# A change to a kernel

A Trainium2 kernel in raw Bass. Each change is traced through the code before it is run; then its result is given, and at the end why.

## The inputs

From the reference program:

~~~python
D_MODEL = 1024
BATCH = 1
SEQ = 512
DEPTH = 2
CTX_LEN = 256
GRID_W = 64
HEAD_DIM = 64
N_GROUPS = 4
GROUP_HEADS = D_MODEL // (N_GROUPS * HEAD_DIM)
GW = GROUP_HEADS * HEAD_DIM
D_MIX = N_GROUPS * GW
DIFF_HALF = HEAD_DIM // 2
Q_BLOCK = 128
ROPE_BASE = 10000.0
DECAY_LORA = 64
ICLR_LORA = 64
GATE_LORA = 128
RWKV_GN_EPS = 64e-5
RWKV_COLS = 3 * GW + 2 * DECAY_LORA + 2 * ICLR_LORA + GATE_LORA
GDN_CONV = 3
GDN_CHUNK = 64
GDN_COLS = 4 * GW + 4 * GROUP_HEADS
WIN_H = 8
WIN_W = 16
ATTN_COLS = 3 * GW
IN_COLS = ATTN_COLS + RWKV_COLS + GDN_COLS + ATTN_COLS
PEER_HEADS = 8
PEER_KEYS = 128
PEER_EXPERTS = PEER_KEYS * PEER_KEYS
PEER_QDIM = 256
PEER_HALF = PEER_QDIM // 2
PEER_TOPK = 16
PEER_BLOCK = 128
DN_ALPHA = (2 * DEPTH) ** 0.25
DN_BETA = (8 * DEPTH) ** -0.25
LN_EPS = 1e-5
kernel_name = 'hybrid_diffusion_parallel_groups_peer'
F32 = jnp.float32
~~~

The reference program's inputs, by name, type and shape:

~~~text
x: float32 [1, 512, 1024]
c: float32 [1, 1024]
ctx: float32 [1, 256, 1024]
c_ctx: float32 [1024]
w_ada: float32 [2, 1024, 6144]
b_ada: float32 [2, 6144]
w_in: float32 [2, 1024, 3728]
w_out: float32 [2, 1024, 1024]
ln_mix_g: float32 [2, 1024]
ln_mix_b: float32 [2, 1024]
ln_ffn_g: float32 [2, 1024]
ln_ffn_b: float32 [2, 1024]
diff_lam: float32 [2, 4, 32]
diff_norm_g: float32 [2, 64]
rwkv_mu: float32 [2, 2, 1152]
rwkv_w0: float32 [2, 2, 256]
rwkv_w2: float32 [2, 2, 64, 256]
rwkv_a0: float32 [2, 2, 256]
rwkv_a2: float32 [2, 2, 64, 256]
rwkv_g2: float32 [2, 128, 256]
rwkv_kk: float32 [2, 256]
rwkv_ka: float32 [2, 256]
rwkv_rk: float32 [2, 4, 64]
rwkv_ln_g: float32 [2, 256]
rwkv_ln_b: float32 [2, 256]
gdn_conv: float32 [2, 3, 768]
gdn_a_log: float32 [2, 2, 4]
gdn_dt_bias: float32 [2, 2, 4]
gdn_norm_g: float32 [2, 64]
nat_rpb: float32 [2, 4, 15, 31]
peer_wq: float32 [2, 1024, 2048]
peer_keys: float32 [2, 8, 2, 128, 128]
peer_u: float32 [2, 16384, 1024]
peer_v: float32 [2, 16384, 1024]
~~~

## The kernel

This version passes the check below. Parts that the changes do not touch are left out, as marked.

~~~python
from contextlib import ExitStack, contextmanager
import numpy as np
import concourse.bass as bass
import concourse.mybir as mybir
F32 = mybir.dt.float32
U32 = mybir.dt.uint32
ALU = mybir.AluOpType
ACT = mybir.ActivationFunctionType
X = mybir.AxisListType.X
P = 128
D = 1024
SEQ = 512
CTX = 256
TOK = CTX + SEQ
TILES = TOK // P
CTX_TILES = CTX // P
DEPTH = 2
GRID_W = 64
HD = 64
HEADS = 4
# ... lines 21 to 36 left out
C = 64
# ... lines 38 to 40 left out
PH, PK, TOPK = 8, 128, 16
EXPERTS = PK * PK
SLOTS = PH * TOPK
ALPHA = (2 * DEPTH) ** 0.25
# ... lines 45 to 67 left out
    for part, pos in ((0, t // GRID_W), (1, t % GRID_W)):
        ang = pos.astype(np.float32)[:, None] * inv
        for half in (0, 1):
# ... lines 71 to 93 left out
def stage(nc, *names, pool_dmas=False):
    with ExitStack() as es:
        sems = [es.enter_context(nc.semaphore(n)) for n in names]
# ... lines 97 to 119 left out
    def link(ins):
        count[0] += 1
        ins.then_inc(sem, 1)
        eng.wait_ge(sem, count[0])
        return ins
# ... lines 125 to 127 left out
def over_rows(row, *shape):
    return row.unsqueeze(0).to_broadcast([P] + list(row.shape))
# ... lines 130 to 141 left out
    act.activation(spare, x, ACT.Square, bias=mv[:, 1:2], accum_out=mv[:, 2:3]).then_inc(squared, 1)
# ... lines 143 to 166 left out
        ps = es.enter_context(psum(nc, 0, "ada_ps", [P, rounds, 512]))
# ... lines 168 to 228 left out
        ps = es.enter_context(psum(nc, l, "qk_ps", [P, 2, 2, 4, P]))
        pairs = lambda x: x.rearrange("p (h g two e) -> p h g two e", h=8, two=2, e=8)
# ... lines 231 to 297 left out
def attend_stage(nc, l, t, s, b, consts):
    tiles = list(range(CTX_TILES, TILES)) + (list(range(CTX_TILES)) if l + 1 < DEPTH else [])
    pairs = [(i, h) for i in tiles for h in range(HEADS)]
    NX, NT = len(pairs), len(tiles)
# ... lines 302 to 305 left out
    BATCHES = ((0, NT - 2), (NT - 2, NT)) if NT > 4 else ((0, NT - 1), (NT - 1, NT))
# ... lines 307 to 318 left out
        ps = es.enter_context(psum(nc, l, "at_ps", [P, 8, 512]))
# ... lines 320 to 598 left out
AS_ROWS = ({1: 0, 2: 1, 4: 2}, {5: 0, 6: 1})
# ... lines 600 to 609 left out
    first, end = col, col + wide
# ... lines 611 to 640 left out
    parts, at = {}, 0
# ... lines 642 to 651 left out
def inflow_stage(nc, l, t, s, opening, consts):
    W, V = RWKV_COLS, GDN_QKV
    ND = 2 * HEADS
# ... lines 655 to 668 left out
        last = 1 if i < CTX_TILES else min(i + 1, TILES - 1)
        return max([order_of[r] for r in products if jobs[r][0] == "scan" and jobs[r][1] <= last], default=-1)
    with ExitStack() as es:
# ... lines 672 to 688 left out
        x8, cols, cols_b = sb("x8", [P, 16, ND]), sb("cols", [P, 2, ND]), sb("cols_b", [P, 2, ND])
        gout, turn_gout, gpost = sb("gout", [P, 2, 2, 2, 2, HD]), sb("turn_gout", [P, 2, 2 * HEADS, TURNED[1] * HALF_HD]), sb("gpost", [P, 2, GW])
        ps = es.enter_context(psum(nc, l, "pp_ps", [P, 8, 512]))
# ... lines 692 to 702 left out
        with stage(nc, *names, pool_dmas=True) as (block, *sems):
# ... lines 704 to 728 left out
            def _(sp):
# ... lines 730 to 739 left out
                def load_weights(n):
                    if n >= 2:
                        sp.wait_ge(ring_done, last_of[load_before(n)] + 1)
                    col, wide = loads[n]
                    sp.dma_start(w[places[n]][:, :, 0:wide], wv[:, :, col:col + wide]).then_inc(w_in[places[n]], 16)
                def load_tile(i):
                    last = needed(i)
# ... lines 747 to 752 left out
                    rows = lambda shift: slice(p_row(i) + shift, p_row(i) + shift + P)
# ... lines 754 to 816 left out
            def _(pe):
                def turn(r):
                    i, half = jobs[r][1:]
# ... lines 820 to 880 left out
            def _(act):
# ... lines 882 to 885 left out
                def keep(r):
                    act.wait_ge(ring_done, r + 1)
                    if jobs[r][0] == "norm":
                        i, half = jobs[r][1:]
                        if half == 0 and i == first_of[kind_of(i)]:
                            act.wait_ge((mod0_in, mod1_in)[kind_of(i)], 32)
                        for k in range(4 * half, 4 * half + 4):
                            by = mod[:, kind_of(i), :, k:k + 1]
# ... lines 894 to 897 left out
                    col, wide = chunk_of(jobs[r])
# ... lines 899 to 972 left out
            def _(v):
# ... lines 974 to 981 left out
                def prepare(i):
# ... lines 983 to 1052 left out
                    for d in range(2):
# ... lines 1054 to 1056 left out
                        last = v.tensor_tensor(to_turn(turn_out, d, 3), halves_of(e_in[:, d]), halves_of(r), ALU.mult)
# ... lines 1058 to 1068 left out
                    for d in range(2):
# ... lines 1070 to 1075 left out
                        for n, (src, by) in ((5, (gk, egap)), (6, (gval, beta))):
                            last = v.tensor_tensor(as_rows(gout, d, AS_ROWS[1][n]), heads_of(src), heads_bc(by[:, hs]), ALU.mult)
# ... lines 1078 to 1098 left out
def load_scans(eng, s, i, dst, landed):
    for k in range(2):
        for d in range(2):
            src = s["scan"][k, d].rearrange("c t g -> (c t) g")[i * P + (0 if d == 0 else 8 * C):i * P + (0 if d == 0 else 8 * C) + P, :]
# ... lines 1103 to 1136 left out
def chunk_stage(nc, l, t, s, wq, w_first, lent, consts):
    first = mix_tiles(l)[0]
# ... lines 1139 to 1143 left out
    with ExitStack() as es:
# ... lines 1145 to 1153 left out
        at = [sb(f"at{k}", [P, N4, C]) for k in range(2)]
# ... lines 1155 to 1163 left out
        ps = es.enter_context(psum(nc, l, "ch_ps", [P, 8, 2, N4, C]))
        G_BANKS, B_BANK, S_BANK, O_BANK = (0, 1, 2), (3, 4), (5, 6), 7
        half = lambda x, b: x[b * C:(b + 1) * C]
# ... lines 1167 to 1177 left out
        with stage(nc, *names, *[f"nat_in{u}" for u in range(SLOTS_IN)]) as (block, *sems):
# ... lines 1179 to 1202 left out
            def _(sp):
# ... lines 1204 to 1223 left out
                def load_first():
# ... lines 1225 to 1232 left out
                    last = 3 if first < CTX_TILES else used
# ... lines 1234 to 1282 left out
            def _(pe):
                of = lambda x: lambda n, b: half(x, b)[:, n, :]
                natural = lambda c, k, q: lambda n, b: half(by_rows(c, k, q), b)[:, n // 2, n % 2, :]
                rows = lambda c, k, q: lambda n, b: half(tp[k][c % 3], b)[:, n, q, :]
# ... lines 1287 to 1485 left out
            def _(v):
# ... lines 1487 to 1529 left out
                def mask_last(c):
                    v.wait_ge(g_done, 2 * c + 2)
                    for j in range(2):
                        ins = v.tensor_tensor(by_pair(rkb[c % 3][:, j]), by_pair(ps[:, G_BANKS[2], j]), over_pairs(near[:, 1]), ALU.mult)
# ... lines 1534 to 1631 left out
def outflow_stage(nc, l, t, s, b, w_first, w_rest, wq, lent, consts):
    tiles = mix_tiles(l)
    first_row = first_rows(lent)
    NT = len(tiles)
    changes = lambda j: j > 0 and (tiles[j] < CTX_TILES) != (tiles[j - 1] < CTX_TILES)
    loads = lambda j: 1 + sum(changes(x) for x in range(1, j + 1))
    with ExitStack() as es:
        sb = lambda n, sh: es.enter_context(sbuf(nc, l, "mx_" + n, sh))
        g, bb, gate = sb("g", [P, D]), sb("b", [P, D]), lent[:, 1, 2 * D:3 * D]
# ... lines 1641 to 1647 left out
        spare = b["sc"][:].rearrange("p a b -> p (a b)")[:, 0:D]
        ps = es.enter_context(psum(nc, l, "mx_ps", [P, 8, 512]))
# ... lines 1650 to 1653 left out
        with stage(nc, *names, *ROUTE_SEMS) as (block, *sems):
# ... lines 1655 to 1660 left out
            def _(sp):
# ... lines 1662 to 1675 left out
                def load_gate(j):
                    if j == 0 or changes(j):
                        if j:
                            sp.wait_ge(z_ready, j)
                        sp.dma_start(gate[:], over_rows(s["mods"][l][kind_of(tiles[j]), 2 * D:3 * D])).then_inc(gate_in, 16)
# ... lines 1681 to 1881 left out
    return pool.indirect_dma_start(dst, None, table, bass.IndirectOffsetOnAxis(ap=index, axis=0))
def top16(v, link, src, spare, vals, inds):
    link(v.max(vals[:, 0:8], src))
    link(v.max_index(inds[:, 0:8], vals[:, 0:8], src))
    link(v.match_replace(out=spare, in_to_replace=vals[:, 0:8], in_values=src, imm_value=-3e38))
    link(v.max(vals[:, 8:16], spare))
    link(v.max_index(inds[:, 8:16], vals[:, 8:16], spare))
ROUTE_SEMS = ["tb_in", "mod_in", "mod_free", "var_ready", "std_ready", "tb_ready", "tr_done", "tbT_ready", "q_done", "q_ready",
# ... lines 1890 to 1895 stand in the diff
    b = {"keys": sb("keys", [P, PH * 2 * PK]), "tb": [sb(f"tb{u}", [P, D]) for u in range(2)], "mod": sb("mod", [P, 2, D]),
         "slot": [sb(f"slot{u}", [P, SLOTS], U32) for u in range(2)], "gates": [sb(f"gates{u}", [P, SLOTS]) for u in range(2)],
         "iota": sb("iota", [P, TOPK]), "tbT": sb("tbT", [P, KT, P]), "qT": sb("qT", [P, 2, 4, P]), "sc": sb("sc", [P, NS, PK]),
         "sc2": sb("sc2", [P, TOPK * TOPK]), "stats": sb("stats", [P, 2, 6]), "mv": sb("mv", [P, 8]),
         "top": sb("top", [P, NS, TOPK]), "topi": sb("topi", [P, NS, TOPK], U32), "topf": sb("topf", [P, NS, TOPK]),
         "best": sb("best", [P, PH, TOPK]), "pos": sb("pos", [P, PH, TOPK], U32),
# ... lines 1902 to 1907 stand in the diff
def route_turn(pe, r, p):
    b, q, ps, n = r["b"], r["q"], r["ps"], p - r["first"]
# ... lines 1910 to 1912 left out
    for h in range(2):
# ... lines 1914 to 1916 left out
        tr.then_inc(q["tr_done"], 1)
def route_query(pe, r, p, hp):
    b, q, ps, n, banks = r["b"], r["q"], r["ps"], p - r["first"], r["q_banks"]
# ... lines 1920 to 1925 left out
        mm = pe.matmul(ps[:, banks[g % len(banks)], x * P:(x + 1) * P], r["wq"][:, k, hp * P:(hp + 1) * P], r["tbT"](p)[:, k, :], start=(k == 0), stop=(k == KT - 1))
# ... lines 1927 to 1932 left out
    b, q, ps, n, banks = r["b"], r["q"], r["ps"], p - r["first"], r["s_banks"]
# ... lines 1934 to 1938 left out
        mm = pe.matmul(ps[:, banks[g % len(banks)], x * P:(x + 1) * P], b["qT"][:, g % 2, x, :], b["keys"][:, hp * PK:(hp + 1) * PK], start=True, stop=True)
# ... lines 1940 to 1944 left out
def route_turned(act, r, p, h):
    b, q, n = r["b"], r["q"], p - r["first"]
    act.wait_ge(q["tr_done"], 2 * n + h + 1)
    act.activation(r["tbT"](p)[:, 4 * h:4 * h + 4, :], r["ps"][:, r["tr_banks"][h]].rearrange("p (k n) -> p k n", k=4), ACT.Copy).then_inc(q["tbT_ready"], 1)
def route_keep_queries(act, r, p, g):
# ... lines 1950 to 1953 left out
    act.activation(b["qT"][:, g % 2].rearrange("p k n -> p (k n)"), r["ps"][:, banks[g % len(banks)]], ACT.Copy).then_inc(q["q_ready"], 1)
def route_keep_scores(act, r, p, g):
# ... lines 1956 to 1959 left out
    act.activation(b["sc"][:, 4 * g:4 * g + 4, :].rearrange("p k n -> p (k n)"), r["ps"][:, banks[g % len(banks)]], ACT.Copy).then_inc(q["s_ready"], 1)
def route_exps(act, r, p, heads=slice(0, PH), ready="gap_ready", done="exp_ready", n=None):
    b, q = r["b"], r["q"]
    act.wait_ge(q[ready], p - r["first"] + 1 if n is None else n)
    act.activation(b["ex"][:, heads], b["best"][:, heads], ACT.Exp).then_inc(q[done], 1)
# ... lines 1965 to 1969 left out
def route_norm_last(v, link, r, p):
# ... lines 1971 to 1977 left out
    v.sem_inc(q["tb_ready"], 1)
    v.sem_inc(q["mod_free"], 1)
def route_search(v, link, r, hp):
    b = r["b"]
    top16(v, link, b["sc"][:, hp, :], b["sc2"][:, 0:PK], b["top"][:, hp, :], b["topi"][:, hp, :])
def route_pair(v, link, r, hs):
# ... lines 1984 to 2002 stand in the diff
    nh = hs.stop - hs.start
    cand, posf = b["cand"], b["posf"]
    eq = cand[:, hs].rearrange("p h k n -> p (h k) n")
    flat = lambda z: z.rearrange("p h k -> p (h k)")
    if step == 0:
        link(v.tensor_tensor(eq, flat(posf[:, x, hs]).unsqueeze(2).to_broadcast([P, nh * TOPK, TOPK]),
                             b["iota"][:].unsqueeze(1).to_broadcast([P, nh * TOPK, TOPK]), ALU.is_equal))
    elif step == 1:
        halves = b["topf"][:].rearrange("p (h two) k -> p h two k", two=2)[:, hs, x]
# ... lines 2012 to 2014 left out
def route_finish(v, link, r, p, hs, slot_ready, exp_ready, n):
    b = r["b"]
    i0, i1, ex, r8 = [b[x] for x in ("i0", "i1", "ex", "r8")]
    cols = slice(hs.start * TOPK, hs.stop * TOPK)
# ... lines 2019 to 2021 left out
    v.sem_inc(slot_ready, 1)
# ... lines 2023 to 2028 left out
    q, m, hs = r["q"], p - r["first"], slice(0, PH)
# ... lines 2030 to 2044 left out
def route_part_step(v, link, r, hs, n, scores_kept, slot_ready, exps):
    q, nh = r["q"], hs.stop - hs.start
# ... lines 2047 to 2073 left out
def peer_stage(nc, l, t, s, b, wq, place, lent, consts, out):
    tiles = mix_tiles(l)
    NT = len(tiles)
# ... lines 2077 to 2080 left out
    with ExitStack() as es:
        sb = lambda n, sh, dt=F32: es.enter_context(sbuf(nc, l, "pe_" + n, sh, dt))
        g, bb = lent[:, 1, 0:D], lent[:, 1, D:2 * D]
        z, y, gate = [lent[:, 0, n * D:(n + 1) * D] for n in range(3)]
# ... lines 2085 to 2089 left out
        ps = es.enter_context(psum(nc, l, "pe_ps", [P, 8, 512]))
# ... lines 2091 to 2093 left out
        with stage(nc, *names, *[f"row_in{k}" for k in range(RING)], *ROUTE_SEMS, pool_dmas=True) as (block, *sems):
            const_in, dots_done, pe_used, gelu_done, w_ready, diag_ready, res_in, gate_in, y_var, y_std, z_ready, stored = sems[:12]
# ... lines 2096 to 2254 left out
            def _(v):
                link = chained(v, dve_step)
                def dot(n):
# ... lines 2258 to 2260 left out
                    v.scalar_tensor_tensor(row, row, 1.0, tb[p % 2][:], ALU.mult, ALU.mult, accum_out=raw[p % 2][:, k:k + 1]).then_inc(dots_done, 1)
                def post(p, part):
                    if part == 0:
                        v.wait_ge(pe_used, SLOTS * (p + 1))
                        v.wait_ge(gate_in, 16 * (1 + loads(p)))
                        v.tensor_tensor(y[:, 0:512], ps[:, y_bank(p), :], gate[:, 0:512], ALU.mult)
                        for rows, held in ((lower, upper), (upper, lower)):
                            last = v.tensor_tensor(y[rows, 512:D], ps[held, y_bank(p) + 1, :], gate[held, 512:D], ALU.mult)
# ... lines 2269 to 2276 left out
                    elif part == 4:
                        if p == 0:
                            v.wait_ge(const_in, 32)
                        link(v.tensor_tensor(z[:], z[:], g[:], ALU.mult))
                    else:
                        v.tensor_tensor(z[:], z[:], bb[:], ALU.add).then_inc(z_ready, 1)
# ... lines 2283 to 2300 left out
                for part in range(6):
                    post(NT - 1, part)
# ... lines 2303 to 2319 stand in the diff
        place = n % RING_EARLY if n < NARROW_AT else (n - NARROW_AT) % RING_LATE
        places.append(place)
        before.append(last.get(place))
        used[place] = used.get(place, 0) + 1
        uses.append(used[place])
        last[place] = n
    return places, before, uses
def route_at(step):
    found = []
    for m, w in ROUTE_FROM.items():
        at = step - w
# ... lines 2331 to 2336 left out
        found += [(m, "step", at - 3)] if 3 <= at < 3 + ROUTE_STEPS else []
    return found
def blend_stage(nc, l, t, s, b, wq, place, lent, consts):
    tiles = GATHERED
# ... lines 2341 to 2347 stand in the diff
    dense_of = {m: DENSE.index(i) for m, i in ROUTED.items() if i in DENSE}
# ... lines 2349 to 2356 stand in the diff
        z, y, gate = [lent[:, 0, n * D:(n + 1) * D] for n in range(3)]
        free = lent[:, 1, 2 * D:3 * D]
        diag = free[:, 0:DIAGS * HALF].rearrange("p (n m) -> p n m", n=DIAGS)
        ring = sb("ring", [P, RING_EARLY - 1, 2 * D])
# ... lines 2361 to 2368 stand in the diff
        pairT, small = sb("pairT", [P, KT, 2 * P]), sb("small", [P, 4 * PK])
        indT, cols = small[:, 0:3 * PK].rearrange("p (a t) -> p a t", a=3), small[:, 3 * PK:4 * PK]
        act_out = [small[:, n * 2 * P:(n + 1) * 2 * P] for n in range(2)]
        by_group = lambda x: x.rearrange("p (a t) -> p a t", t=GROUP)
# ... lines 2373 to 2375 left out
        ps = es.enter_context(psum(nc, l, "bl_ps", [P, 8, 512]))
        y_bank = lambda p: 4 + 2 * (p % 2)
# ... lines 2378 to 2388 stand in the diff
            u_in, v_in, g_in = (u0_in, u1_in), (v0_in, v1_in), (g0_in, g1_in)
            tbs = {m: y if m in dense_of else tb[gather_of[m] % 2][:] for m in ROUTED}
            r = {"b": b, "q": dict(zip(ROUTE_SEMS, rs)), "ps": ps, "q_banks": (0,), "s_banks": (1,), "tr_banks": (0, 1), "wq": wq,
                 "consts": consts, "first": 1, "tb_from": None, "mod_loads": lambda m: 1 if m > 1 else 0,
                 "tb": lambda m: tbs[m], "tbT": lambda m: pairT[:, :, dense_of[m] * P:(dense_of[m] + 1) * P] if m in dense_of else b["tbT"],
                 "slot": lambda m: slot[gather_of.get(m, 0) % 2], "gates": lambda m: gates[gather_of.get(m, 0) % 2]}
            q = r["q"]
            tb_in, mod_in, mod_free, tb_ready, tr_done, q_ready, s_ready, slot_ready, half_slot, dve_step = [
# ... lines 2397 to 2401 left out
            def _(pool):
                for n in range(N):
# ... lines 2404 to 2409 left out
                    if before[n] is not None:
                        if before[n] < DENSE_FROM:
                            pool.wait_ge(pe_used, before[n] + 1)
                        else:
                            pool.wait_ge(summed, before[n] - DENSE_FROM + 1)
                    gather_row(pool, t["peer_uv"], ring_row(n), slot[p % 2][:, k:k + 1]).then_inc(row_in[place_of[n]], 16)
                pool.wait_ge(summed, N - DENSE_FROM)
            @block.sync
            def _(sp):
                def route_loads(m):
                    if m == 3:
                        sp.wait_ge(z_ready, 1)
                    if m in gather_of and gather_of[m] >= 2:
                        sp.wait_ge(dots_done, SLOTS * (gather_of[m] - 1))
                    if m > 1:
                        sp.wait_ge(tb_ready, m - 1)
                    sp.dma_start(tbs[m], s["h"][ROUTED[m]]).then_inc(tb_in, 16)
# ... lines 2427 to 2435 stand in the diff
                    if i == 3:
# ... lines 2437 to 2445 stand in the diff
                def store_gates(n):
                    sp.wait_ge(evicted, GROUP // BATCH * (n + 1))
                    sp.dma_start(s["gate"][n], staging.rearrange("p i t -> p (i t)")).then_inc(gates_out, 16)
# ... lines 2449 to 2452 left out
                def load_gates(n):
                    sp.dma_start(dg[n % 2].rearrange("p a i t -> p a (i t)"), s["gate"].rearrange("a p n -> p a n")[:, :, n * BLOCKS_A_LOAD * GROUP:(n + 1) * BLOCKS_A_LOAD * GROUP]).then_inc(g_in[n % 2], 16)
                def next_block(k):
# ... lines 2456 to 2459 left out
                    if k and k + 1 < PK:
                        load_v(k + 1)
                    if k and k % BLOCKS_A_LOAD == 0 and k // BLOCKS_A_LOAD + 1 < PK // BLOCKS_A_LOAD:
                        load_gates(k // BLOCKS_A_LOAD + 1)
# ... lines 2464 to 2471 stand in the diff
                    if step == ROUTE_FROM[2] - 40:
# ... lines 2473 to 2496 stand in the diff
                    if step == 2 * SLOTS + 14:
                        route_loads(5)
                    if step == 3 * SLOTS + 13:
                        store(2)
                        load_residual(3)
                        load_residual(4)
                    if step == 3 * SLOTS + 30:
                        sp.wait_ge(q_ready, 4 * len(ROUTED))
                        for n in range(2):
                            col, wide = next_loads[n]
                            sp.dma_start(next_w[n][:, :, 0:wide], t["w_in"][l + 1].rearrange("(k p) n -> p k n", p=P)[:, :, col:col + wide]).then_inc(next_in, 16)
# ... lines 2508 to 2514 left out
                sp.wait_ge(stored_z, 16 * 4)
                sp.wait_ge(stored_tb, 16 * 2)
            @block.tensor
            def _(pe):
                def weigh(n):
                    p, k = n // SLOTS, n % SLOTS
                    if k == 0 and p >= 2:
                        pe.wait_ge(z_ready, p - 1)
                    pe.wait_ge(diag_ready, n + 1)
# ... lines 2524 to 2528 left out
                    mm.then_inc(pe_used, 1)
# ... lines 2530 to 2557 left out
                def turn_picks(d):
                    pe.wait_ge(ind_ready, d + 1)
                    if d:
                        pe.wait_ge(evicted, BATCHES // 2)
                    else:
                        pe.wait_ge(half_s_kept, LATER_GROUPS)
                    for n, x in enumerate((b["i0"], b["i1"], b["ex"])):
                        tr = pe.transpose(ps[:, 2, n * P:(n + 1) * P], x[:].rearrange("p h k -> p (h k)"), consts["ident"][:])
                    tr.then_inc(ind_turned, 1)
                def form(f):
                    pe.wait_ge(picked, f + 1)
# ... lines 2569 to 2575 stand in the diff
                    if k < 2:
                        pe.wait_ge(evicted, BATCHES)
# ... lines 2578 to 2582 left out
                def sums(k):
                    pe.wait_ge(mult_done, k + 1)
                    pe.wait_ge(v_in[k % 2], 16 * (k // 2 + 1))
                    if k == 0:
                        pe.wait_ge(banks_free, 2)
                    for d in range(2):
                        for c in range(2):
                            mm = pe.matmul(ps[:, 4 + 2 * d + c, :], act_out[k % 2][:, d * P:(d + 1) * P], dv[k % 2][:, c * 512:(c + 1) * 512], start=(k == 0), stop=(k == PK - 1))
                    mm.then_inc(block_sums, 1)
                for step in range(N):
                    if step < DENSE_FROM:
                        weigh(step)
                    if step < SLOTS and step in PART_QUERY_AT:
# ... lines 2596 to 2608 stand in the diff
                        if k + 1 < PK:
                            dots(k + 1)
                        sums(k)
            @block.scalar
            def _(act):
# ... lines 2614 to 2616 left out
                def weight(n):
                    p, k = n // SLOTS, n % SLOTS
                    col = slice(k, k + 1)
                    act.wait_ge(dots_done, n + 1)
                    act.activation(wts[:, col], raw[:, col], ACT.Gelu).then_inc(gelu_done, 1)
                    act.wait_ge(gelu_done, n + 1)
                    act.activation(wts[:, col], wts[:, col], ACT.Copy, scale=gates[p % 2][:, col]).then_inc(w_ready, 1)
                    if n < DENSE_FROM:
                        act.wait_ge(w_ready, n + 1)
                        if n >= DIAGS:
                            act.wait_ge(pe_used, n - DIAGS + 1)
                        act.activation(diag[:, n % DIAGS, :], consts["eye"][:], ACT.Copy, scale=wts[:, col]).then_inc(diag_ready, 1)
                def part_keep_queries(grp):
# ... lines 2630 to 2632 left out
                    act.activation(b["qT"][:, grp % 2].rearrange("p k n -> p (k n)"), ps[:, grp % 2], ACT.Copy).then_inc(half_q_kept, 1)
                def part_keep_scores(grp):
                    first = 4 * (OUT_GROUPS + grp)
                    act.wait_ge(half_s_done, grp + 1)
                    act.activation(b["sc"][:, first:first + 4, :].rearrange("p k n -> p (k n)"), ps[:, 2 + grp % 2], ACT.Copy).then_inc(half_s_kept, 1)
                def routing(m, what, x=None):
# ... lines 2639 to 2649 left out
                    if what == "exps":
                        if m - 1 in dense_of:
                            act.wait_ge(ind_turned, dense_of[m - 1] + 1)
                        route_exps(act, r, m)
                def keep_picks(d):
                    act.wait_ge(ind_turned, d + 1)
                    if d:
                        act.wait_ge(picked, BATCHES // 2)
# ... lines 2658 to 2667 stand in the diff
                        act.wait_ge(block_sums, k - 1)
                    act.activation(act_out[k % 2], ps[:, 2 + k % 2, 0:2 * P], ACT.Gelu).then_inc(act_done, 1)
                for step in range(N):
# ... lines 2671 to 2673 left out
                    if step < SLOTS and step - 1 in PART_SCORE_AT:
                        part_keep_scores(PART_SCORE_AT.index(step - 1))
# ... lines 2676 to 2683 stand in the diff
                        routing(*job)
# ... lines 2685 to 2691 stand in the diff
                        if k + 1 < PK:
                            activate(k + 1)
                for i in (4, 5):
                    if i not in post_at or post_at[i] + 3 >= N:
                        root(ymv, y_var, y_std, i + 1)
            @block.vector
            def _(v):
                link = chained(v, dve_step)
                def dot(n):
# ... lines 2701 to 2703 left out
                    v.scalar_tensor_tensor(row, row, 1.0, tb[p % 2][:], ALU.mult, ALU.mult, accum_out=raw[:, k:k + 1]).then_inc(dots_done, 1)
                def halves(out, p, op):
                    op(out[:, 0:512], ps[:, y_bank(p), :], slice(0, P), slice(0, 512))
                    for rows, held in ((lower, upper), (upper, lower)):
                        last = op(out[rows, 512:D], ps[held, y_bank(p) + 1, :], held, slice(512, D))
                    return last
                def begin_sum():
# ... lines 2711 to 2716 stand in the diff
                    v.wait_ge(w_ready, n + 1)
                    row, by = ring_row(n)[:, D:2 * D], wts[:, k:k + 1]
                    if k == 0:
                        v.tensor_scalar(acc, row, by, None, ALU.mult).then_inc(summed, 1)
                    else:
                        if n > DENSE_FROM:
                            v.wait_ge(summed, n - DENSE_FROM)
                        v.scalar_tensor_tensor(acc, row, by, acc, ALU.mult, ALU.add).then_inc(summed, 1)
# ... lines 2725 to 2756 stand in the diff
                def pick(f):
# ... lines 2758 to 2770 stand in the diff
                    v.sem_inc(slot_ready, 1)
                    v.wait_ge(q["exp_ready"], m)
                    link(v.tensor_reduce(r8[:, 0], ex[:], X, ALU.add))
                    link(v.reciprocal(r8[:, 1], r8[:, 0]))
                    v.tensor_tensor(ex[:], ex[:], r8[:, 1].unsqueeze(2).to_broadcast([P, PH, TOPK]), ALU.mult).then_inc(ind_ready, 1)
                def routing(m, what, x=None):
                    if what == "norm_first":
                        route_norm_first(v, link, r, m)
# ... lines 2779 to 2785 stand in the diff
                        else:
                            route_step(v, link, r, m, x)
# ... lines 2788 to 2791 left out
                    v.tensor_tensor(by_group(act_out[k % 2]), by_group(act_out[k % 2]), dg[n % 2][:, :, k % BLOCKS_A_LOAD, :], ALU.mult).then_inc(mult_done, 1)
                for step in range(N):
# ... lines 2794 to 2799 stand in the diff
                        add(step - 1)
                    for i, at in post_at.items():
# ... lines 2802 to 2807 left out
                    if step in form_at:
                        pick(form_at[step])
                    for part in range(1, len(PARTS)):
                        if step < SLOTS and step in PART_AT[part - 1]:
                            kept_before = (PARTS[part].start - PARTS[1].start) // 2
                            route_part_step(v, link, r, PARTS[part], PART_AT[part - 1][step], lambda group: (half_s_kept, kept_before + group + 1), half_slot, part)
                add(N - 1)
                for i in (4, 5):
                    for part in range(6):
                        at = post_at[i] + part + (1 if part > 2 else 0) if i in post_at else N
                        if at >= N:
                            post(i, part)
def build(nc, t, out):
# ... lines 2821 to 2913 left out
~~~

## The check

Each version is built for the chip and then run in the instruction-level simulator with its race detector on. The run must end, and the outputs must be finite and agree with the reference within bounds. A version can fail by a data race, a semaphore race, a deadlock, NaN or inf, wrong values, a read of memory that it has not written, or a refusal by the build. The simulator fills memory that was never written with NaN and refuses most reads of bytes that still belong to an earlier tile.

## Change 1, to the kernel above

~~~diff
--- before.py
+++ after.py
@@ -1890,6 +1890,9 @@
               "s_done", "s_ready", "gap_ready", "exp_ready", "slot_ready", "half_gap", "half_exp", "half_slot",
               "half_q_done", "half_q_kept", "half_s_done", "half_s_kept", "dve_step"]
 ROUTE_STEPS = 33
+CAND_ROWS = ((0, 4, TOPK), (4, TOPK, 4))
+CAND_AT = (0, 4 * TOPK)
+CANDS = 4 * TOPK + 4 * (TOPK - 4)
 def route_buffers(nc, l, es):
     NS = 2 * PH
     sb = lambda n, sh, dt=F32: es.enter_context(sbuf(nc, l, "ro_" + n, sh, dt))
@@ -1902,6 +1905,7 @@
          "half": sb("half", [P, PH, TOPK], U32), "posf": sb("posf", [P, 2, PH, TOPK]), "i0": sb("i0", [P, PH, TOPK]), "i1": sb("i1", [P, PH, TOPK]),
          "ex": sb("ex", [P, PH, TOPK]), "r8": sb("r8", [P, 2, PH])}
     b["cand"] = b["sc"][:].rearrange("p a b -> p (a b)").rearrange("p (h k n) -> p h k n", h=PH, k=TOPK)
+    b["pairs"] = b["sc"][:].rearrange("p a b -> p (a b)").rearrange("p (h n) -> p h n", h=PH)
     return b
 def route_places(b):
     return {"tb": lambda p: b["tb"][p % 2], "tbT": lambda p: b["tbT"], "slot": lambda p: b["slot"][p % 2], "gates": lambda p: b["gates"][p % 2]}
@@ -1984,19 +1988,29 @@
     b = r["b"]
     nh = hs.stop - hs.start
     halves = b["top"][:].rearrange("p (h two) k -> p h two k", two=2)[:, hs]
-    link(v.tensor_tensor(b["cand"][:, hs], halves[:, :, 0].unsqueeze(3).to_broadcast([P, nh, TOPK, TOPK]),
-                         halves[:, :, 1].unsqueeze(2).to_broadcast([P, nh, TOPK, TOPK]), ALU.add))
+    for n, (first, last, wide) in enumerate(CAND_ROWS):
+        rows, at = last - first, CAND_AT[n]
+        ins = v.tensor_tensor(b["pairs"][:, hs, at:at + rows * wide].rearrange("p h (k n) -> p h k n", k=rows),
+                              halves[:, :, 0, first:last].unsqueeze(3).to_broadcast([P, nh, rows, wide]),
+                              halves[:, :, 1, 0:wide].unsqueeze(2).to_broadcast([P, nh, rows, wide]), ALU.add)
+    link(ins)
 def route_best(v, link, r, h):
     b = r["b"]
-    top16(v, link, b["cand"][:, h].rearrange("p a b -> p (a b)"), b["sc2"][:], b["best"][:, h, :], b["pos"][:, h, :])
+    top16(v, link, b["pairs"][:, h, 0:CANDS], b["sc2"][:, 0:CANDS], b["best"][:, h, :], b["pos"][:, h, :])
 def route_gaps(v, link, r, hs, gap_ready):
     b = r["b"]
     best, pos, posf, half, r8 = [b[x] for x in ("best", "pos", "posf", "half", "r8")]
     link(v.tensor_copy(r8[:, 0, hs], best[:, hs, 0]))
     v.tensor_tensor(best[:, hs], best[:, hs], r8[:, 0, hs].unsqueeze(2).to_broadcast([P, hs.stop - hs.start, TOPK]), ALU.subtract).then_inc(gap_ready, 1)
-    for x, (op, by) in enumerate(((ALU.logical_shift_right, 4), (ALU.bitwise_and, 15))):
-        link(v.tensor_scalar(half[:, hs], pos[:, hs], by, None, op))
-        link(v.tensor_copy(posf[:, x, hs], half[:, hs]))
+    first, second, spare = posf[:, 0, hs], posf[:, 1, hs], b["i1"][:, hs]
+    for x, by in ((first, 4), (second, 2)):
+        link(v.tensor_scalar(half[:, hs], pos[:, hs], by, None, ALU.logical_shift_right))
+        link(v.tensor_copy(x, half[:, hs]))
+    link(v.scalar_tensor_tensor(first, second, -12.0, first, ALU.add, ALU.max))
+    link(v.tensor_copy(second, pos[:, hs]))
+    link(v.tensor_scalar(spare, first, -4.0, -48.0, ALU.mult, ALU.add))
+    link(v.scalar_tensor_tensor(spare, first, -16.0, spare, ALU.mult, ALU.max))
+    link(v.tensor_tensor(second, second, spare, ALU.add))
     link(v.tensor_copy(b["topf"][:, 2 * hs.start:2 * hs.stop], b["topi"][:, 2 * hs.start:2 * hs.stop]))
 def route_extract(v, link, r, hs, n):
     b, x, step = r["b"], n // 3, n % 3
@@ -2303,17 +2317,19 @@
 GATHERED = [0, 1, 2, 5]
 DENSE = [3, 4]
 ROUTED = {1: 1, 2: 3, 3: 4, 4: 2, 5: 5}
-ROUTE_FROM = {1: 52, 2: 104, 3: 150, 4: 198, 5: 300}
+ROUTE_FROM = {1: 52, 2: 102, 3: 152, 4: 200, 5: 300}
 RING_EARLY, RING_LATE = 7, 4
-NARROW_AT = 21 * RING_EARLY
-DENSE_FROM, DENSE_TO = 286, 498
+DENSE_FROM = 286
+NARROW_AT = 41 * RING_EARLY
+BLOCKS_FROM, BLOCKS_TO = 291, 503
 GROUP = 32
 GROUPS = 2 * P // GROUP
-BATCH = 4
+BATCH = 2
 BATCHES = 2 * P // BATCH
-FORM_AT = [152 + 3 * f // 2 for f in range(BATCHES // 2)] + [203 + 12 * f // 5 for f in range(BATCHES // 2)]
+FORM_AT = [147 + f for f in range(BATCHES // 2)] + [217 + f for f in range(BATCHES // 2)]
 BLOCKS_A_LOAD = 4
-PICKS_AT = (ROUTE_FROM[2] + 3 + ROUTE_STEPS, FORM_AT[BATCHES // 2] - 4)
+PICKS_AT = (ROUTE_FROM[2] + 3 + ROUTE_STEPS, FORM_AT[BATCHES // 2] - 3)
+KEEP_AT = DENSE_FROM
 def ring_places(slots):
     last, used, places, before, uses = {}, {}, [], [], []
     for n in range(slots):
@@ -2341,7 +2357,7 @@
     NT = len(tiles)
     N = NT * SLOTS
     place_of, before, uses = ring_places(N)
-    blocks_at = {DENSE_FROM + (DENSE_TO - DENSE_FROM) * k // PK: k for k in range(PK)}
+    blocks_at = {BLOCKS_FROM + (BLOCKS_TO - BLOCKS_FROM) * k // PK: k for k in range(PK)}
     assert len(blocks_at) == PK
     form_at = {step: f for f, step in enumerate(FORM_AT)}
     gather_of = {m: GATHERED.index(i) for m, i in ROUTED.items() if i in GATHERED}
@@ -2349,8 +2365,8 @@
     routed_as = {p: m for m, p in gather_of.items()}
     posts = [("gathered", 0), ("gathered", 1), ("gathered", 2), ("dense", 0), ("dense", 1), ("gathered", 3)]
     post_tile = [tiles[p] if kind == "gathered" else DENSE[p] for kind, p in posts]
-    post_at = {0: SLOTS + 3, 1: 2 * SLOTS + 3, 2: 3 * SLOTS + 3, 3: DENSE_TO + 4, 4: DENSE_TO + 11}
-    gate_loads = [1 + (1 if i >= CTX_TILES else 0) for i in post_tile]
+    post_at = {0: SLOTS + 3, 1: 300, 2: 3 * SLOTS + 3, 3: BLOCKS_TO + 3, 4: BLOCKS_TO + 10}
+    gate_loads = [1, 2, 3, 3, 3, 3]
     with ExitStack() as es:
         sb = lambda n, sh, dt=F32: es.enter_context(sbuf(nc, l, "bl_" + n, sh, dt))
         g, bb = lent[:, 1, 0:D], lent[:, 1, D:2 * D]
@@ -2361,8 +2377,8 @@
         ring_row = lambda n: ring[:, place_of[n] - 1, :] if place_of[n] else place[:]
         lower, upper = slice(0, HALF), slice(HALF, P)
         shared = ring[:, RING_LATE - 1:RING_EARLY - 1, :].rearrange("p a n -> p (a n)")
-        staging = shared[:, 0:PK * GROUP].rearrange("p (i t) -> p i t", t=GROUP)
-        picks = shared[:, PK * GROUP:PK * GROUP + 4 * BATCH * PK].rearrange("p (w u t i) -> p w u t i", w=2, u=2, t=BATCH)
+        staging = lent.rearrange("p a n -> p (a n)")[:, D:5 * D].rearrange("p (i t) -> p i t", t=GROUP)
+        firsts, seconds = [z[:, n * 2 * BATCH * PK:(n + 1) * 2 * BATCH * PK].rearrange("p (u t i) -> p u t i", u=2, t=BATCH) for n in range(2)]
         du = [shared[:, n * D:(n + 1) * D].rearrange("p (k e) -> p k e", k=KT) for n in range(2)]
         dv = [shared[:, (2 + n) * D:(3 + n) * D] for n in range(2)]
         dg = [shared[:, (4 + n) * D:(5 + n) * D].rearrange("p (a i t) -> p a i t", a=GROUPS, t=GROUP) for n in range(2)]
@@ -2378,11 +2394,11 @@
         z_of = lambda i: tb[0][:] if i in (3, 5) else z
         next_loads = projection_order()[1][:2]
         next_w = opening_views(wq[:].rearrange("p k n -> p (k n)"))["w"]
-        names = ["const_in", "dots_done", "pe_used", "summed", "gelu_done", "w_ready", "diag_ready", "res_z_in", "res_tb_in", "gate_in", "y_var", "y_std", "z_ready",
+        names = ["const_in", "dots_done", "pe_used", "summed", "gelu_done", "w_ready", "diag_ready", "res_z_in", "res_tb_in", "res_y_in", "gate_in", "y_var", "y_std", "z_ready",
                  "stored_z", "stored_tb", "next_in", "cols_in", "ind_ready", "ind_turned", "ind_kept", "picked", "formed", "evicted", "gates_out",
                  "u0_in", "u1_in", "v0_in", "v1_in", "g0_in", "g1_in", "block_dots", "act_done", "mult_done", "block_sums", "banks_free"]
         with stage(nc, *names, *[f"row_in{k}" for k in range(RING_EARLY)], *ROUTE_SEMS, pool_dmas=True) as (block, *sems):
-            (const_in, dots_done, pe_used, summed, gelu_done, w_ready, diag_ready, res_z_in, res_tb_in, gate_in, y_var, y_std, z_ready,
+            (const_in, dots_done, pe_used, summed, gelu_done, w_ready, diag_ready, res_z_in, res_tb_in, res_y_in, gate_in, y_var, y_std, z_ready,
              stored_z, stored_tb, next_in, cols_in, ind_ready, ind_turned, ind_kept, picked, formed, evicted, gates_out,
              u0_in, u1_in, v0_in, v1_in, g0_in, g1_in, block_dots, act_done, mult_done, block_sums, banks_free, *sems) = sems
             row_in, rs = sems[:RING_EARLY], sems[RING_EARLY:]
@@ -2427,9 +2443,12 @@
                     if m == 2:
                         sp.wait_ge(mod_free, 1)
                         sp.dma_start(mod[:], over_rows(s["mods"][l][kind_of(ROUTED[m]), 3 * D:5 * D]).rearrange("p (a n) -> p a n", a=2)).then_inc(mod_in, 16)
+                def load_norm():
+                    for dst, src in ((g[:], over_rows(t["ln_ffn_g"][l])), (bb[:], over_rows(t["ln_ffn_b"][l]))):
+                        sp.dma_start(dst, src).then_inc(const_in, 16)
                 def load_gate(i):
                     if i == 0 or gate_loads[i] != gate_loads[i - 1]:
-                        if i:
+                        if i == 2:
                             sp.wait_ge(z_ready, i)
                         sp.dma_start(gate[:], over_rows(s["mods"][l][kind_of(post_tile[i]), 5 * D:6 * D])).then_inc(gate_in, 16)
                 def load_residual(i):
@@ -2437,9 +2456,12 @@
                         sp.wait_ge(dots_done, 3 * SLOTS)
                     elif i == 5:
                         sp.wait_ge(stored_tb, 16)
-                    elif i:
+                    elif i > 1:
                         sp.wait_ge(stored_z, 16 * min(i, 3))
-                    sp.dma_start(z_of(i), s["h"][post_tile[i]]).then_inc(res_tb_in if i in (3, 5) else res_z_in, 16)
+                    if i == 1:
+                        sp.dma_start(y[:], s["h"][post_tile[i]]).then_inc(res_y_in, 16)
+                    else:
+                        sp.dma_start(z_of(i), s["h"][post_tile[i]]).then_inc(res_tb_in if i in (3, 5) else res_z_in, 16)
                 def store(i):
                     sp.wait_ge(z_ready, i + 1)
                     sp.dma_start(s["h"][post_tile[i]], z_of(i)).then_inc(stored_tb if i in (3, 5) else stored_z, 16)
@@ -2464,8 +2486,7 @@
                 sp.wait_ge(dots_done, 4)
                 sp.dma_start(cols, t["k_cols"]).then_inc(cols_in, 16)
                 route_loads(1)
-                for dst, src in ((g[:], over_rows(t["ln_ffn_g"][l])), (bb[:], over_rows(t["ln_ffn_b"][l]))):
-                    sp.dma_start(dst, src).then_inc(const_in, 16)
+                load_norm()
                 load_residual(0)
                 load_gate(0)
                 for step in range(N):
@@ -2473,24 +2494,27 @@
                         route_loads(2)
                     if step == SLOTS + 13:
                         store(0)
-                        load_residual(1)
-                        load_gate(1)
                         route_loads(3)
                     if step == ROUTE_FROM[4] - 30:
                         route_loads(4)
                     for n in range(GROUPS):
-                        if step == FORM_AT[GROUP // BATCH * (n + 1) - 1] + 3:
+                        if step == FORM_AT[GROUP // BATCH * (n + 1) - 1] + 4:
                             store_gates(n)
                     if step == FORM_AT[-1] + 4:
                         sp.wait_ge(gates_out, 16 * GROUPS)
-                        sp.wait_ge(formed, BATCHES)
+                        load_residual(1)
+                        load_gate(1)
+                        load_norm()
+                    if step == DENSE_FROM + 1:
+                        sp.wait_ge(pe_used, DENSE_FROM)
+                        sp.wait_ge(summed, 1)
                         load_u(0)
                         load_gates(0)
                         load_v(0)
                         load_u(1)
                         load_v(1)
                         load_gates(1)
-                    if step == 2 * SLOTS + 13:
+                    if step == post_at[1] + 8:
                         store(1)
                         load_residual(2)
                         load_gate(2)
@@ -2569,7 +2593,7 @@
                     if f >= 2:
                         pe.wait_ge(evicted, f - 1)
                     for n in range(BATCH):
-                        mm = pe.matmul(ps[:, 2 + f % 2, n * PK:(n + 1) * PK], picks[:, 0, f % 2, n], picks[:, 1, f % 2, n], start=True, stop=True)
+                        mm = pe.matmul(ps[:, 2 + f % 2, n * PK:(n + 1) * PK], firsts[:, f % 2, n], seconds[:, f % 2, n], start=True, stop=True)
                     mm.then_inc(formed, 1)
                 def dots(k):
                     pe.wait_ge(u_in[k % 2], 16 * (k // 2 + 1))
@@ -2596,13 +2620,13 @@
                         part_query(PART_QUERY_AT.index(step))
                     if step < SLOTS and step in PART_SCORE_AT:
                         part_scores(PART_SCORE_AT.index(step))
-                    if step in form_at:
-                        form(form_at[step])
+                    if step - 1 in form_at:
+                        form(form_at[step - 1])
                     if step in PICKS_AT:
                         turn_picks(PICKS_AT.index(step))
                     for job in route_at(step):
                         routing(*job)
-                    if step == DENSE_FROM - 1:
+                    if step == BLOCKS_FROM - 1:
                         dots(0)
                     if step in blocks_at:
                         k = blocks_at[step]
@@ -2658,10 +2682,12 @@
                     act.activation(indT, ps[:, 2, 0:3 * P].rearrange("p (a t) -> p a t", a=3), ACT.Copy).then_inc(ind_kept, 1)
                 def evict(f):
                     act.wait_ge(formed, f + 1)
-                    if f % (GROUP // BATCH) == 0 and f:
+                    if f == 0:
+                        act.wait_ge(z_ready, 1)
+                    elif f % (GROUP // BATCH) == 0:
                         act.wait_ge(gates_out, 16 * (f // (GROUP // BATCH)))
                     at = f % (GROUP // BATCH) * BATCH
-                    act.activation(staging[:, :, at:at + BATCH].rearrange("p i t -> p t i"), ps[:, 2 + f % 2].rearrange("p (t i) -> p t i", t=BATCH), ACT.Copy).then_inc(evicted, 1)
+                    act.activation(staging[:, :, at:at + BATCH].rearrange("p i t -> p t i"), ps[:, 2 + f % 2, 0:BATCH * PK].rearrange("p (t i) -> p t i", t=BATCH), ACT.Copy).then_inc(evicted, 1)
                 def activate(k):
                     act.wait_ge(block_dots, k + 1)
                     if k >= 2:
@@ -2676,8 +2702,8 @@
                     if step in PART_EXPS_AT:
                         part = 1 + PART_EXPS_AT.index(step)
                         route_exps(act, r, 0, PARTS[part], "half_gap", "half_exp", part)
-                    if step - 2 in form_at:
-                        evict(form_at[step - 2])
+                    if step - 3 in form_at:
+                        evict(form_at[step - 3])
                     if step - 1 in PICKS_AT:
                         keep_picks(PICKS_AT.index(step - 1))
                     for job in route_at(step):
@@ -2685,7 +2711,7 @@
                     for i, at in post_at.items():
                         if step == at + 3:
                             root(ymv, y_var, y_std, i + 1)
-                    if step == DENSE_FROM - 1:
+                    if step == BLOCKS_FROM - 1:
                         activate(0)
                     if step in blocks_at:
                         k = blocks_at[step]
@@ -2711,6 +2737,10 @@
                     v.wait_ge(pe_used, DENSE_FROM)
                     halves(free, DENSE_FROM // SLOTS, lambda out, x, rows, at: v.tensor_copy(out, x)).then_inc(banks_free, 1)
                     v.wait_ge(banks_free, 2)
+                def keep_sum():
+                    v.wait_ge(pe_used, 2 * SLOTS)
+                    v.wait_ge(formed, BATCHES)
+                    halves(z, 1, lambda out, x, rows, at: v.tensor_copy(out, x)).then_inc(banks_free, 1)
                 def add(n):
                     p, k = n // SLOTS, n % SLOTS
                     acc = free if p == 2 else y
@@ -2725,32 +2755,36 @@
                 def post(i, part):
                     kind, p = posts[i]
                     zz = z_of(i)
-                    scaled = y if i < 2 or i == 5 else free
+                    scaled = y if i in (0, 5) else free
                     if part == 0:
                         v.wait_ge(gate_in, 16 * gate_loads[i])
                         if kind == "dense":
                             v.wait_ge(block_sums, PK)
                             link(v.tensor_tensor(scaled.rearrange("p (c n) -> p c n", c=2), ps[:, 4 + 2 * p:6 + 2 * p, :], gate.rearrange("p (c n) -> p c n", c=2), ALU.mult))
-                        elif i < 2:
-                            v.wait_ge(pe_used, SLOTS * (i + 1))
-                            v.wait_ge(tr_done, 4 if i == 0 else 6)
-                            last = halves(y, p, lambda out, x, rows, at: v.tensor_tensor(out, x, gate[rows, at], ALU.mult))
-                            if i == 1:
-                                v.sem_inc(banks_free, 1)
-                            link(last)
+                        elif i == 0:
+                            v.wait_ge(pe_used, SLOTS)
+                            v.wait_ge(tr_done, 4)
+                            link(halves(y, p, lambda out, x, rows, at: v.tensor_tensor(out, x, gate[rows, at], ALU.mult)))
+                        elif i == 1:
+                            v.wait_ge(banks_free, 2)
+                            link(v.tensor_tensor(z, z, gate, ALU.mult))
                         else:
                             v.wait_ge(summed, SLOTS * (p + 1) - DENSE_FROM)
                             link(v.tensor_tensor(scaled, scaled, gate, ALU.mult))
                     elif part == 1:
-                        v.wait_ge(res_tb_in if i in (3, 5) else res_z_in, 16 * {0: 1, 1: 2, 2: 3, 3: 1, 4: 4, 5: 2}[i])
-                        link(v.scalar_tensor_tensor(zz, zz, ALPHA, scaled, ALU.mult, ALU.add))
+                        if i == 1:
+                            v.wait_ge(res_y_in, 16)
+                            link(v.scalar_tensor_tensor(z, y, ALPHA, z, ALU.mult, ALU.add))
+                        else:
+                            v.wait_ge(res_tb_in if i in (3, 5) else res_z_in, 16 * {0: 1, 2: 2, 3: 1, 4: 3, 5: 2}[i])
+                            link(v.scalar_tensor_tensor(zz, zz, ALPHA, scaled, ALU.mult, ALU.add))
                     elif part == 2:
                         ln_first(v, link, zz, ystats, ymv, y_var)
                     elif part == 3:
                         ln_last(v, link, zz, zz, ymv, y_std, i + 1)
                     elif part == 4:
-                        if i == 0:
-                            v.wait_ge(const_in, 32)
+                        if i < 2:
+                            v.wait_ge(const_in, 32 * (i + 1))
                         link(v.tensor_tensor(zz, zz, g[:], ALU.mult))
                     else:
                         v.tensor_tensor(zz, zz, bb[:], ALU.add).then_inc(z_ready, 1)
@@ -2758,13 +2792,13 @@
                     d, at = f // (BATCHES // 2), f % (BATCHES // 2) * BATCH
                     v.wait_ge(ind_kept, d + 1)
                     if f == 0:
-                        v.wait_ge(pe_used, NARROW_AT)
                         v.wait_ge(cols_in, 16)
+                        v.wait_ge(stored_z, 16)
                     if f >= 2:
                         v.wait_ge(formed, f - 1)
                     for n in range(BATCH):
-                        v.tensor_scalar(picks[:, 0, f % 2, n], cols, indT[:, 0, at + n:at + n + 1], indT[:, 2, at + n:at + n + 1], ALU.is_equal, ALU.mult)
-                    v.tensor_tensor(picks[:, 1, f % 2], cols.unsqueeze(1).to_broadcast([P, BATCH, PK]),
+                        v.tensor_scalar(firsts[:, f % 2, n], cols, indT[:, 0, at + n:at + n + 1], indT[:, 2, at + n:at + n + 1], ALU.is_equal, ALU.mult)
+                    v.tensor_tensor(seconds[:, f % 2], cols.unsqueeze(1).to_broadcast([P, BATCH, PK]),
                                     indT[:, 1, at:at + BATCH].unsqueeze(2).to_broadcast([P, BATCH, PK]), ALU.is_equal).then_inc(picked, 1)
                 def finish_dense(m):
                     ex, r8 = b["ex"], b["r8"]
@@ -2779,7 +2813,7 @@
                     if what == "norm_last":
                         route_norm_last(v, link, r, m)
                     if what == "step":
-                        if m - 1 in dense_of and x == 26:
+                        if m - 1 in dense_of and x == 25:
                             v.wait_ge(ind_turned, dense_of[m - 1] + 1)
                         if m in dense_of and x == ROUTE_STEPS - 1:
                             finish_dense(m)
@@ -2794,6 +2828,8 @@
                     if step in blocks_at:
                         weighted(blocks_at[step])
                     dot(step)
+                    if step == KEEP_AT:
+                        keep_sum()
                     if step == DENSE_FROM:
                         begin_sum()
                     if step > DENSE_FROM:
~~~

### Trace

1. Hunks in order.
 - Constants: CAND_ROWS, CAND_AT (0, 64) and CANDS = 64+48 = 112.
 - Route buffers: `b["pairs"]`, a view of `sc`.
 - `route_pair`, `route_best`, `route_gaps`: compact candidates, new decode, `i1` as scratch.
 - Schedule: ROUTE_FROM moved, NARROW_AT = 287, BLOCKS 291..503, BATCH 2, FORM_AT 147..210 and 217..280, PICKS_AT (138, 214), KEEP_AT 286.
 - `post_at[1]` = 300, and a gate_loads list.
 - `staging` moves from `shared` to `lent` columns D:5D; the picks move into `z` as `firsts`/`seconds`.
 - New semaphore `res_y_in`.
 - SP: `load_norm`, load_gate, load_residual, step placement.
 - PE: `form` one step later, `dots(0)` at 290.
 - ACT: evict three steps late, with a `z_ready` wait.
 - DVE: `keep_sum`, post 1 rewritten, pick waits, the x == 25 wait.

2. Are the candidates complete? The pair (i, j) can be in the top 16 only if (i+1)(j+1) ≤ 16. Rows 0..3 keep 16 columns. Row 4 needs j ≤ 2 and has 4. The set is enough. The region per head is 256 wide, columns 0..111 are written, and `pairs[:, h, 0:CANDS]` reads exactly those. The first of the two adds carries no increment, but both run on VectorE, whose queue is strict FIFO, and `link(ins)` sits on the later one.

3. Decode.
 - pos=0: first max(0,-12)=0, spare max(0,-48)=0, second 0.
 - pos=63: first max(3,3)=3, spare max(-48,-60)=-48, second 15.
 - pos=64: first 4, spare -64, second 0.
 - pos=111: 27-12=15 against 6 gives 15, spare max(-240,-108)=-108, second 3.
 All are right, and all are below 2^24. Each dependent instruction is linked.

4. Scratch `i1` for m=3 must not be written before the PE transposes m=2's picks. The 33 steps fit 16 searches, one pair, 8 bests, gaps, 6 extracts and finish, which puts gaps at x=25; the body of `route_step` is left out. The wait `x == 25` on `ind_turned` matches. For m=4 that is step 228, with turn_picks(1) at 214.

5. Form pipeline, banks 2 and 3. form(f) at step 148+f waits `evicted, f - 1`, whose last increment comes from evict(f-2) at ACT step 148+f. That evict needs form(f-2), issued at PE step 146+f. No cycle. pick(f) waits `formed, f - 1`, which covers form(f-2), the last reader of slot f%2. turn_picks(1) at 214 waits evicted 64, and evict(63) is at 213. Bank 2 is read by keep_picks(1) before pick(64), which waits `ind_kept` 2; this closes.

6. `firsts` and `seconds`: 2·2·128 = 512 columns each, filling `z`. pick(0) waits `stored_z, 16`, so tile 0 has left `z`. The next writer of `z` is `keep_sum` at 286, which waits `formed, BATCHES`. Closed.

7. `staging` is `lent` flattened, columns D:5D, 4096 = 128·32. By `z, y, gate = [lent[:, 0, n * D:(n + 1) * D] ...]`, with `g, bb = lent[:, 1, 0:D], lent[:, 1, D:2 * D]`, it covers `y`, `gate`, `g` and `bb`. Who else uses those between steps 147 and 284? Post 0 runs at 131..137, reading all four, and evict(0) waits `z_ready, 1`, so that use closes.

8. What of `y` as a routing buffer? The unchanged line is `tbs = {m: y if m in dense_of else tb[...]}`. ROUTED gives m=2→tile 3 and m=3→tile 4, DENSE is [3, 4], so dense_of = {2: 0, 3: 1} and tbs[3] is `y`. SP at step SLOTS+13 = 141 runs `store(0)`, then `route_loads(3)`: it waits `z_ready, 1` and `tb_ready, 2`, then `sp.dma_start(tbs[m], s["h"][ROUTED[m]])` writes all of `y`, signalling `tb_in`.

9. Evict(0) comes at ACT step 150 and writes `staging[:, :, 0:2]`, flat columns D+32i and D+32i+1 for i = 0..127. For i = 0..31 these are columns of `y`. Its waits are `formed, 1` and `z_ready, 1`. Could one of them carry the DMA's completion?
 - `formed` 1 comes from form(0), which waits `picked` 1.
 - pick(0) at 147 waits `ind_kept` 1, `cols_in` 16 and `stored_z` 16.
 - `stored_z` 16 is the completion of store(0), issued before the load of `y`; the load's completion is on `tb_in` alone.
 The routing of m=3 starts at ROUTE_FROM[3] = 152, after steps 147..150 in program order on DVE and ACT, so its wait on `tb_in` cannot precede pick(0) or evict(0). Nothing orders the DMA write of `y` with ACT's write of the same bytes.

10. Even if the load lands early, evictions continue at 151, 152 and on, while the norm and the transposes of m=3 use `y`. No printed wait in `evict` mentions `tb_ready` or `tr_done`. Tile 4's routing input would be damaged, and store_gates(0) at step 166 would read staging columns shared with it. Before the change staging lay in `shared`, away from `y`.

11. Ring narrowing: row 286 has place 6, inside `shared`. SP at step 287 waits `pe_used, 286` and `summed, 1`, covering row 286's sum. Rows from 287 use places 0..3. Blocks load afterwards. Clean.

12. Post 1: `keep_sum` reads banks 6 and 7 after `pe_used, 256` and raises `banks_free` to 1; begin_sum raises it to 2; `sums(0)` waits 2. The residual enters `y` at step 284, after `gates_out, 64`, and begin_sum copies p=2 to `free`. `res_z_in` counts 1, 2, 3 for i = 0, 2, 4. const_in 64 and gate_in 32 match the reloads. `stored_z` reaches 64 from tiles 0, 1, 2 and 4. The first write to `y` as accumulator belongs to the last gathered tile, at row 384 and after post 1. No fault.

13. Whether `lent` accepts `.rearrange` directly depends on how it is passed in; those lines are left out.

14. Ranking: the race of step 9 is met near step 150 of the blend stage and holds whatever the timing, since no edge exists. The damaged routing of step 10 follows from the same overlap and would be seen later. No deadlock was found before it. The forecast is a data race between SP's load of tile 4 into `y` and ACT's eviction into `staging`.

Verdict before the run: it fails with a data race (chance of passing: 6 in 100).

### Result

The version deadlocked.

~~~text
DeadlockException: Deadlock detected!
simulate(): machine quiescent with 5 timeline(s) still parked — deadlock:
  Core 0: SP is stuck at I-15654 (DMACopy, kernel.py:2467): z_ready (Sem112) is 5 and must be >= 6. Everything found on this core that adds to it has run; DVE I-29429 (TensorTensor, kernel.py:2790) is the last in program order.
  Core 0: ACT is stuck at I-29436 (EventSemaphore, just after kernel.py:2640): barrier_Pool_Activation_PE_DVE_SP_release (Sem97) is 0 and must be >= 1. PL I-29445 (EventSemaphore, just before kernel.py:108) would add 4, but comes 1 instruction after I-29444, where PL is stuck; 13 more instructions would add to it.
  Core 0: DVE is stuck at I-29440 (EventSemaphore, just after kernel.py:2790): barrier_Pool_Activation_PE_DVE_SP_release (Sem97) is 0 and must be >= 1. PL I-29445 (EventSemaphore, just before kernel.py:108) would add 4, but comes 1 instruction after I-29444, where PL is stuck; 13 more instructions would add to it.
  Core 0: PE is stuck at I-29438 (EventSemaphore, just after kernel.py:2614): barrier_Pool_Activation_PE_DVE_SP_release (Sem97) is 0 and must be >= 1. PL I-29445 (EventSemaphore, just before kernel.py:108) would add 4, but comes 1 instruction after I-29444, where PL is stuck; 13 more instructions would add to it.
  Core 0: PL is stuck at I-29444 (EventSemaphore, just after kernel.py:1882): barrier_Pool_Activation_PE_DVE_SP_gather (Sem96) is 3 and must be >= 4. SP I-29441 (Drain, just after kernel.py:2467) would add 1, but comes 3 instructions after I-15654, where SP is stuck; 52 more instructions would add to it.
~~~

## Trying a fix

SP holds in `store`, where `z_ready` is 5 and needs 6: one of six posts never signalled. N is 4*128 = 512. `post_at[3]` became `BLOCKS_TO + 3` = 506, so part 5 falls at 506+5+1 = 512. The step loop ends at 511 (its post test is left out, likely the same sum), and DVE's tail visits only posts 4 and 5. The barrier waits follow from that. The repair must issue that part; adding post 3 to the tail keeps the schedule. Separately, steps 8 to 10 of the trace hold: `staging` covers `y`, still tile 4's routing input. That input must live elsewhere: `tb[0]` is idle between gathered tiles 0 and 2, provided the load of m=4 waits for m=3's transposes, `tr_done` 6.

~~~diff
--- before.py
+++ after.py
@@ -2404,5 +2404,5 @@
             row_in, rs = sems[:RING_EARLY], sems[RING_EARLY:]
             u_in, v_in, g_in = (u0_in, u1_in), (v0_in, v1_in), (g0_in, g1_in)
-            tbs = {m: y if m in dense_of else tb[gather_of[m] % 2][:] for m in ROUTED}
+            tbs = {m: y if m == 2 else tb[gather_of.get(m, 0) % 2][:] for m in ROUTED}
             r = {"b": b, "q": dict(zip(ROUTE_SEMS, rs)), "ps": ps, "q_banks": (0,), "s_banks": (1,), "tr_banks": (0, 1), "wq": wq,
                  "consts": consts, "first": 1, "tb_from": None, "mod_loads": lambda m: 1 if m > 1 else 0,
@@ -2436,4 +2436,6 @@
                     if m == 3:
                         sp.wait_ge(z_ready, 1)
+                    if m == 4:
+                        sp.wait_ge(tr_done, 6)
                     if m in gather_of and gather_of[m] >= 2:
                         sp.wait_ge(dots_done, SLOTS * (gather_of[m] - 1))
@@ -2849,5 +2851,5 @@
                             route_part_step(v, link, r, PARTS[part], PART_AT[part - 1][step], lambda group: (half_s_kept, kept_before + group + 1), half_slot, part)
                 add(N - 1)
-                for i in (4, 5):
+                for i in (3, 4, 5):
                     for part in range(6):
                         at = post_at[i] + part + (1 if part > 2 else 0) if i in post_at else N
~~~

The tail now issues post 3's part 5 before post 4, so `z_ready` reaches 6. `z_ready` 1 follows tile 0's last dot and m=2's transposes, freeing `tb[0]` for m=3 and `y` for evictions; `tr_done` 6 protects `tb[0]` before m=4 loads. No space is added. The new wait sits at step 170, after m=3 starts at 152, so a cycle is unlikely. Left-out routing lines and another hidden race remain the risk. Chance of passing: 77 in 100.

The patched version passed the check.

The run confirms that the six posts now signal; the patched version was not run on a chip. The tail hunk cures the deadlock. Step 8 holds: `tbs[3]` was `y`, and `staging` covers `y`. That steps 9 and 10 hold, and that "m=3 starts at 152", are guesses at left-out lines: the failing run reported no race. No run tested the `tb[0]` and `tr_done` hunks alone. No run showed that the move of m=3's input out of `y` was needed. Once that input is in `tb[0]`, `tb_ready` 3 alone does not protect it from the load of m=4, since `tb_ready` 3 comes from the norm of m=3 and does not cover its transposes.

## Why change 1 failed

Every part of a post must be issued either by the step loop or by the tail. The rule comes from the code and the message. The previous start, `DENSE_TO + 4` = 502, put the last part at 508, which protected the same tail. A chip would hang too: the wait is unsatisfiable, which the Trainium skill's hang-debugging page lists as a cause (not run).

The trace in hindsight. The forecast was wrong. Step 12 checked the semaphore totals of the posts but never placed their parts on the step axis, and so assumed six `z_ready` increments. It also misread one count: `sp.wait_ge(gates_out, 16 * GROUPS)` waits for 128, since `GROUPS` is 8, and not for 64.

Steps 9 and 10 claimed a race between the load of `y` and `evict(0)`. They took ROUTE_FROM[3] = 152 as the first use of the loaded tile by routing. `route_at` works with `at = step - w`, and its printed part places only the 33 routing steps, at `3 <= at < 3 + ROUTE_STEPS`; nothing printed says that the norm and transposes start no earlier than 152. The claim that nothing orders the load before the eviction was thus unproved. The failing run reported no such race. The patched version moves that load to `tb[0]`, so its pass does not test the claim.

Step 14's statement that the race holds "whatever the timing" was unproved too, and its finding of no deadlock fell with the run.

To carry over. When a scheduled start moves towards the end of an unrolled step loop, compute the step of every part and check that each one beyond the last step is covered by the tail, then recount the semaphore those parts raise.
